# A change to a kernel

A Trainium2 kernel in raw Bass. Each change is traced through the code before it is run; then its result is given, and at the end why.

## The inputs

From the reference program:

~~~python
D_MODEL = 1024
BATCH = 1
SEQ = 512
DEPTH = 2
N_A_LAYERS = DEPTH // 2
N_B_LAYERS = DEPTH - N_A_LAYERS
GLA_HEADS = 4
GLA_DK = D_MODEL // 2 // GLA_HEADS
GLA_DV = D_MODEL // GLA_HEADS
GLA_GATE_RANK = 16
GLA_GATE_NORM = 16.0
GLA_CHUNK = 64
FOX_HEADS = 16
FOX_DH = D_MODEL // FOX_HEADS
FOX_BLOCK = 128
N_EXPERTS = 16
N_GROUPS = 4
EXPERTS_PER_GROUP = N_EXPERTS // N_GROUPS
TOP_K = 2
D_EXPERT = D_MODEL // 2
ALPHA = float((2 * DEPTH) ** 0.25)
BETA = float((8 * DEPTH) ** -0.25)
LN_EPS = 1e-5
RMS_EPS = 1e-6
kernel_name = "yoco_gla_fox_grouped_moe_deepnorm"
_drawn_inputs = setup_inputs
def setup_inputs(seed: int = 0) -> dict:
    key = jax.random.key(seed)
    ks = jax.random.split(key, 24)
    def nrm(k, shape, scale):
        return jax.random.normal(k, shape, jnp.float32) * scale
    HK = GLA_HEADS * GLA_DK
    HV = GLA_HEADS * GLA_DV
    FD = FOX_HEADS * FOX_DH
    s_in = D_MODEL ** -0.5
    x = nrm(ks[0], (BATCH, SEQ, D_MODEL), 1.0)
    gla_w_in = jnp.concatenate([
        nrm(ks[1], (N_A_LAYERS, D_MODEL, 2 * HK), s_in),
        nrm(ks[2], (N_A_LAYERS, D_MODEL, HV), s_in * BETA),
        nrm(ks[3], (N_A_LAYERS, D_MODEL, HV + GLA_GATE_RANK), s_in),
    ], axis=-1)
    gla_w_gk = nrm(ks[4], (N_A_LAYERS, GLA_GATE_RANK, HK), GLA_GATE_RANK ** -0.5)
    gla_b_gk = nrm(ks[5], (N_A_LAYERS, HK), 0.1)
    gla_norm_g = 1.0 + nrm(ks[6], (N_A_LAYERS, GLA_DV), 0.02)
    gla_w_out = nrm(ks[7], (N_A_LAYERS, HV, D_MODEL), (HV ** -0.5) * BETA)
    kv_w = jnp.concatenate([
        nrm(ks[8], (D_MODEL, FD), s_in),
        nrm(ks[9], (D_MODEL, FD), s_in * BETA),
        nrm(ks[10], (D_MODEL, FOX_HEADS), s_in),
    ], axis=-1)
    forget_bias = jax.random.uniform(ks[11], (FOX_HEADS,), jnp.float32, minval=1.0, maxval=4.0)
    fox_w_qg = nrm(ks[12], (N_B_LAYERS, D_MODEL, 2 * FD), s_in)
    fox_w_out = nrm(ks[13], (N_B_LAYERS, FD, D_MODEL), (FD ** -0.5) * BETA)
    router_w = nrm(ks[14], (D_MODEL, N_EXPERTS), s_in)
    router_bias = nrm(ks[15], (N_EXPERTS,), 0.01)
    moe_w_gate = nrm(ks[16], (DEPTH, N_EXPERTS, D_MODEL, D_EXPERT), s_in)
    moe_w_up = nrm(ks[17], (DEPTH, N_EXPERTS, D_MODEL, D_EXPERT), s_in)
    moe_w_down = nrm(ks[18], (DEPTH, N_EXPERTS, D_EXPERT, D_MODEL), (D_EXPERT ** -0.5) * BETA)
    ln_g = 1.0 + nrm(ks[19], (DEPTH, 2, D_MODEL), 0.02)
    ln_b = nrm(ks[20], (DEPTH, 2, D_MODEL), 0.02)
    return {"x": x, "gla_w_in": gla_w_in, "gla_w_gk": gla_w_gk, "gla_b_gk": gla_b_gk,
            "gla_norm_g": gla_norm_g, "gla_w_out": gla_w_out, "kv_w": kv_w,
            "forget_bias": forget_bias, "fox_w_qg": fox_w_qg, "fox_w_out": fox_w_out,
            "router_w": router_w, "router_bias": router_bias, "moe_w_gate": moe_w_gate,
            "moe_w_up": moe_w_up, "moe_w_down": moe_w_down, "ln_g": ln_g, "ln_b": ln_b}
def setup_inputs(seed=0):
    import zlib
    import numpy as np
    out = dict(_drawn_inputs(seed))
    spreads = {}
    factors = {'gla_norm_g': 2.938}
    for name, (base, spread) in spreads.items():
        noise = np.random.default_rng([zlib.crc32(name.encode()), seed]).standard_normal(out[name].shape)
        drawn = base * np.exp(spread * noise) if base else spread * noise
        out[name] = __import__('jax').numpy.asarray(drawn.astype(out[name].dtype))
    for name, factor in factors.items():
        out[name] = (out[name] * factor).astype(out[name].dtype)
    return out
~~~

## The kernel

This version passes the check below. Parts that the changes do not touch are left out, as marked.

~~~python
from contextlib import ExitStack
import concourse.bass as bass
from concourse import mybir
F32 = mybir.dt.float32
F32R = mybir.dt.float32r
BF16 = mybir.dt.bfloat16
I32 = mybir.dt.int32
U32 = mybir.dt.uint32
ALU = mybir.AluOpType
ACT = mybir.ActivationFunctionType
AX = mybir.AxisListType
P = 128
BANK = 512
class Steps:
    def __init__(self, sem):
        self.sem, self.n = sem, 0
    def mark(self, ins):
        self.n += 1
        ins.then_inc(self.sem, 1)
    def settle(self, eng):
        eng.wait_ge(self.sem, self.n)
def yoco_trunk(nc, x, gla_w_in, gla_w_gk, gla_b_gk, gla_norm_g, gla_w_out, kv_w, forget_bias, fox_w_qg,
               fox_w_out, router_w, router_bias, moe_w_gate, moe_w_up, moe_w_down, ln_g, ln_b, out):
    _, S, D = x.shape
    DEPTH, E, _, DE = moe_w_gate.shape
# ... lines 26 to 31 left out
    DH = fox_w_out.shape[1] // H_B
# ... lines 33 to 35 left out
    T = S // P
    TABLES = 6
    K = D // P
# ... lines 39 to 43 left out
    LN_EPS, RMS_EPS, GATE_NORM = 1e-5, 1e-6, 16.0
# ... lines 45 to 83 left out
        L, p = (0, n) if n < fox0 else (1, n - fox0)
        return L, p, 2 * p % PAIRED, (2 * p + 1) % PAIRED
    def released_for(n, high):
        L, p, lo_slot, hi_slot = mix_piece(n)
# ... lines 88 to 91 left out
    with ctx:
        def sb(name, shape, dt=F32):
            return ctx.enter_context(nc.sbuf_tensor(name, shape, dt))
        def sem(name):
            return ctx.enter_context(nc.semaphore(name))
# ... lines 97 to 99 left out
        H = sb("resid", [P, T, D])
        feat_at = -(-nc.sbuf_base // 32) * 32
        hT_hi = sb("featT", [P, K, S], F32R)
        turned = nc.alloc_sbuf_tensor_at("turned", [P, K, S], F32, offset=feat_at)
        hT_lo = ring_r[:, RING - 1, :].rearrange("p (k n) -> p k n", k=K)
        arena_at = -(-nc.sbuf_base // 32) * 32
        arena = sb("arena", [P, 18624])
        hidT_r = nc.alloc_sbuf_tensor_at("hidT_r", [P, 2, BANK], F32R, offset=arena_at + 4 * 5120)
        high_r = nc.alloc_sbuf_tensor_at("high_r", [P, 2, HALF], F32R, offset=arena_at + 4 * 6144)
        xgT_r = nc.alloc_sbuf_tensor_at("xgT_r", [P, 2, 2, D], F32R, offset=arena_at + 4 * 10240)
        ident = sb("ident", [P, P])
        in_chunk = sb("in_chunk", [P, P])
        upto = sb("upto", [P, P])
# ... lines 113 to 119 stand in the diff
        iota_e = sb("iota_e", [P, E])
        row_id = sb("row_id", [P, T])
        pair_no = sb("pair_no", [P, 6 * GROUPS])
        pair_of = sb("pair_of", [P, E, 3])
        counts = sb("counts", [1, E + 1], I32)
        parts = sb("parts", [1, E], I32)
        scan = sb("scan", [1, 2, 8 + E])
        part3 = sb("part3", [1, E])
        carry = sb("carry", [1, 1])
        ln_mv = sb("ln_mv", [P, T, 2])
        ln_bn = sb("ln_bn", [P, T, 2, 6])
        ln_r = sb("ln_r", [P, T, 3])
        half = sb("half", [P, T * H_A])
        tokv = sb("tokv", [P, TABLES, 2], U32)
        tokg = sb("tokg", [P, TABLES])
        cold_rows = sb("cold_rows", [P, 2], U32)
        cold_gate = sb("cold_gate", [P, 1])
        cold_rank = sb("cold_rank", [P, T])
# ... lines 138 to 144 stand in the diff
            for d in dims:
                n *= d
            v = arena[:, off:off + n]
            if len(dims) == 2:
                v = v.rearrange("p (a b) -> p a b", a=dims[0])
            if len(dims) == 3:
                v = v.rearrange("p (a b c) -> p a b c", a=dims[0], b=dims[1])
            return v
        ln_p = at(0, 2, D)
# ... lines 154 to 158 left out
        gr_in, wgk = at(16384, S)[0:RANK + 1, :], at(16896, HK)[0:RANK + 1, :]
        normg = at(17536, DV)
        narrow_raw = at(10240, 3, K * E)
# ... lines 162 to 168 stand in the diff
        gate_a = at(10240, 2, BANK)
        decay_b = at(0, 2, 2, S)
        gate_b = at(2048, 2, S)
# ... lines 172 to 183 left out
        Hp = at(2048, T, D)
# ... lines 185 to 206 left out
        rt = [at(14656 + 64 * n, T, E) for n in range(12)]
# ... lines 208 to 218 left out
        par_loaded, gkw_loaded, wgk_loaded = sem("par_loaded"), sem("gkw_loaded"), sem("wgk_loaded")
        consts, pairs_known = sem("consts"), sem("pairs_known")
        tp_done, tp_act, tp_dve = sem("tp_done"), sem("tp_act"), sem("tp_dve")
        proj_done = sem("proj_done")
        ev_act, ev_dve = sem("ev_act"), sem("ev_dve")
        dve_step, act_step, pool_step = sem("dve_step"), sem("act_step"), sem("pool_step")
        gr_done, gr_ev, z_done, z_min, z_abs, z_ln = (
            sem(n) for n in ("gr_done", "gr_ev", "z_done", "z_min", "z_abs", "z_ln"))
# ... lines 227 to 231 left out
        rms_in, rms_out, normed = sem("rms_in"), sem("rms_out"), sem("normed")
        gated = sem("gated")
        lnp_loaded = sem("lnp_loaded")
# ... lines 235 to 242 stand in the diff
            sem(n) for n in ("rt_logits", "rt_in", "rt_exp", "rt_picked", "rt_ranks", "rt_ready"))
        rt_info, rt_total = sem("rt_info"), sem("rt_total")
        pads_clear = sem("pads_clear")
# ... lines 246 to 252 left out
        c_copy, c_rank, c_hot, c_tbl, c_idx, c_gat, c_xt, c_xe = (
            sem("cold_" + n) for n in ("copy", "rank", "hot", "tbl", "idx", "gathered", "xt", "xt_ev"))
# ... lines 255 to 272 left out
        units = []
# ... lines 274 to 282 left out
        U_GLA_TAIL = len(units)
# ... lines 284 to 293 left out
        U_PAIRS = len(units)
# ... lines 295 to 299 left out
            for m in range(4):
                plan("gb", PIECE_G[half_], 4 * half_ + m, "act")
        U_OUT = len(units)
# ... lines 303 to 308 stand in the diff
            if U_FOX <= u < U_PAIRS:
                return (7, 4, 5, 2, 3, 4, 5, 2)[u - U_FOX]
            return (u - U_PAIRS) % 2 if U_PAIRS <= u < U_OUT else 2 + u % 4
# ... lines 312 to 314 left out
        def ends_piece(u):
            return all(x_[1] != units[u][1] for x_ in units[u + 1:])
        halves_of = [(u, h) for u in range(U_PAIRS + 2, U_OUT) for h in range(2)]
# ... lines 318 to 333 left out
        def taken(u):
            e = units[u][3]
            return (ev_act if e == "act" else ev_dve), sum(1 for x_ in units[:u + 1] if x_[3] == e)
# ... lines 337 to 341 left out
        TP_X, TP_MIX, TP_L0 = 0, [1], 2
# ... lines 343 to 348 left out
        def dealt(v, m):
            return v.rearrange("p (q m) -> p m q", m=m)
        def blocks(v, m):
            return v.rearrange("p (m q) -> p m q", m=m)
# ... lines 353 to 361 left out
        def _(sp):
            for t in range(T):
                sp.dma_start(H[:, t, :], x[0, t * P:(t + 1) * P, :]).then_inc(x_loaded[t], 16)
            def load(slot, src):
                dst = ring[:, slot, :].rearrange("p (k n) -> p k n", k=src.shape[1])
                sp.dma_start(dst, src).then_inc(w_loaded[slot], 16)
            def cols(w, c):
                return w[:, c * BANK:(c + 1) * BANK].rearrange("(k p) n -> p k n", p=P)
            def straight(n0, srcs):
                for m, src in enumerate(srcs):
# ... lines 372 to 374 left out
                    if n in (fox0, fox0 + 1):
                        held = [m for m in range(HALVES) if half_slot(0, m)[0] == mix_piece(n)[2]]
                        sp.wait_ge(half_used, half_count(0, held[-1]))
                    if released_for(n, False):
                        sp.wait_ge(w_free, released_for(n, False))
                    load(mix_piece(n)[2], src)
                    if n == 3:
# ... lines 382 to 387 stand in the diff
                for done in scattered:
                    sp.wait_ge(done, 16 * (SCATTERED // 2) * (L + 1))
                for t in range(T):
                    sp.dma_start(H[:, t, :], sum_rows[t * P:(t + 1) * P, :]).then_inc(sums_loaded[t], 16)
            def experts(L):
                for n in range(HALVES):
                    kind, e = turns[n // 2]
                    h = n % 2
                    if n < 2:
                        sp.wait_ge(w_free, before_moe[L] - 2)
                    elif n < RAW_HALVES:
                        sp.wait_ge(w_free, before_moe[L])
                        if n == 4:
                            sp.wait_ge(last_rows_stored, 32 * (L + 1))
                        if n == 6:
                            sp.wait_ge(gathered[0], 16 * (8 * L + 1))
                    else:
                        sp.wait_ge(half_used, half_count(L, n - RAW_HALVES))
# ... lines 406 to 408 left out
                    ks = src.shape[1] // 2
                    sp.dma_start(ring[:, slot, c].rearrange("p (k f) -> p k f", k=ks),
                                 src[:, h * ks:(h + 1) * ks, :]).then_inc(half_loaded[n % RAW_HALVES], 16)
# ... lines 412 to 418 left out
            for t in range(T - 1):
                sp.wait_ge(ln_ready, 3 * T + t + 1)
                sp.dma_start(out[0][t * P:(t + 1) * P, :], H[:, t, :]).then_inc(stored, 16)
            for p in range(2):
                c = slice(p * BANK, (p + 1) * BANK)
                sp.wait_ge(ln_ready, 4 * T + p)
                sp.dma_start(out[0][(T - 1) * P:T * P, c], H[:, T - 1, c]).then_inc(stored, 16)
            sp.wait_ge(stored, 16 * (T + 1))
        @block.gpsimd
        def _(pool):
# ... lines 429 to 431 left out
            def const(ins):
                n_const[0] += 1
                ins.then_inc(consts, 1)
            def settle():
                pool.wait_ge(consts, n_const[0])
# ... lines 437 to 579 left out
        def _(pe):
# ... lines 581 to 596 left out
            def unit(u, frees=0, ks=range(K)):
                kind, piece, blk, _ = units[u]
                if ks[0] == 0 and bank_before(u) is not None:
                    pe.wait_ge(*taken(bank_before(u)))
                o = ps[:, bank_of(u), :]
                _, _, lo_slot, hi_slot = mix_piece(piece)
                w_hi, w_lo = (ring_r[:, slot, :].rearrange("p (k n) -> p k n", k=K)
                              for slot in (hi_slot, lo_slot))
                first = u == 0 or all(x_[1] != piece for x_ in units[:u])
                for k in ks:
                    if first and k % (K // CHUNKS) == 0:
                        pe.wait_ge(w_low, CHUNKS * piece + k // (K // CHUNKS) + 1)
                    if kind in ("qa", "ka", "qb", "kb", "gb"):
                        f = slice(blk % 4 * P, (blk % 4 + 1) * P)
                        mm = products(o, (w_hi[:, k, f], w_lo[:, k, f]), hT_block(k, slice(0, S)), k)
                    elif kind == "ob":
                        t = blk[1]
                        if u == U_OUT:
                            pe.wait_ge(o_low, k + 1)
                        left = pair_high(k)[:, t * P:(t + 1) * P], o_lo[:, t, k * P:(k + 1) * P]
                        mm = products(o, left, (w_hi[:, k, :], w_lo[:, k, :]), k)
                    else:
                        t = blk[1]
                        mm = products(o, hT_block(k, slice(t * P, (t + 1) * P)), (w_hi[:, k, :], w_lo[:, k, :]), k)
                if ks[-1] == K - 1:
                    mm.then_inc(proj_done, 1)
                    if frees:
                        if u == U_FOX + T - 1:
                            pe.wait_ge(*taken(U_FOX))
                        marker(frees)
            def marker(frees):
                pe.matmul(ps[:, 7, BANK - 2:BANK], ident[:, :], ident[:, 0:2], start=True, stop=True
                          ).then_inc(w_free, frees)
# ... lines 630 to 637 left out
            def tail(L):
                u0, src, _, _ = tails[L]
                for s in range(T):
                    if s == T - 1:
                        pe.wait_ge(o_ev, 4 * H_A)
                    unit(u0 + s, frees=1 if s == T - 1 else 0)
                for s in range(T + 1):
                    if s < T:
                        unit(u0 + T + s, frees=1 if s == T - 1 else 0)
# ... lines 647 to 688 stand in the diff
                pe.wait_ge(rt_picked, L + 1)
                for t in range(T):
                    for s in range(t + 1):
# ... lines 692 to 704 left out
            def sum_next_to_last(t, with_residual=False):
                for b in range(2):
                    for v in (y_hi, y_lo):
                        pe.matmul(ps[:, SUM_BANKS[t][b], :], onehot[:, 0, t * P:(t + 1) * P],
                                  v[:, 0, b * BANK:(b + 1) * BANK], start=v is y_hi and not with_residual, stop=False,
                                  skip_group_check=True)
            def sum_last(t, L):
                for b in range(2):
                    if t == 0:
                        pe.wait_ge(*((y_ev, 2 * E * (L + 1)) if b == 0 else (y_last, L + 1)))
                    pe.matmul(ps[:, SUM_BANKS[t][b], :], onehot[:, 1, t * P:(t + 1) * P].bitcast(F32),
                              yb[:, 1, b * BANK:(b + 1) * BANK], start=False, stop=True,
                              skip_group_check=True).then_inc(summed, 1)
# ... lines 718 to 905 left out
            def chunk_states(h, t):
                if t == 0:
                    if h == 0:
                        pe.wait_ge(*taken(U_GLA_TAIL - 2))
                        pe.wait_ge(*taken(U_GLA_TAIL - 1))
# ... lines 911 to 913 left out
                elif t == 1:
                    if h == 0:
                        pe.wait_ge(*taken(U_GLA_TAIL - 4))
                        pe.wait_ge(*taken(U_GLA_TAIL - 3))
# ... lines 918 to 926 left out
            def head_output(h, t):
# ... lines 928 to 933 left out
                mm = pe.matmul(ps[:, 6 + t % 2, 0:DV], att[h % 2][:, t, :], mix[:, t, h * DV:(h + 1) * DV], start=True,
                               stop=False, skip_group_check=True)
                for c in range(CPT):
                    n = CPT * t + c
                    if n:
                        mm = pe.matmul(ps[c * CH:(c + 1) * CH, 6 + t % 2, 0:DV],
                                       q_a[:, h, n * CH:(n + 1) * CH], states[:, n, :],
# ... lines 941 to 951 stand in the diff
                    attend(0)
                unit(u, frees=1 if u % T == T - 1 else 0)
            for h in range(H_A):
# ... lines 955 to 966 left out
            for t in range(T):
                if t == 0:
                    pe.wait_ge(ln_ready, T + 1)
                    transpose_tile(TP_L0, 0, H)
                    sum_last(T - 1, 0)
                pe.wait_ge(tp_dve, 2 * (4 * TP_L0 + t + 1))
                unit(U_FOX + t, ks=range(K // 2))
                if t < T - 1:
                    pe.wait_ge(ln_ready, T + t + 2)
# ... lines 976 to 990 left out
            def scores(s):
                p, i = divmod(s, T)
                if i == 0:
                    pe.wait_ge(*taken(unit_of("kb", p)))
                    pe.wait_ge(*taken(unit_of("qb", p)))
# ... lines 996 to 1011 left out
            def values(p):
# ... lines 1013 to 1017 left out
                for n in range(T):
                    for a in range(2):
                        c = p * P + a * DH
                        mm = pe.matmul(ps[a * DH:(a + 1) * DH, VALUE, n * P:S], v_b[:, n, c:c + DH],
                                       prob_t[:, a, n, n * P:S], start=n == 0, stop=n == T - 1,
                                       skip_group_check=True)
                mm.then_inc(pv_done, 1)
            unit(U_PAIRS)
            unit(U_PAIRS + 1)
            for s in (ev_act, ev_dve):
                pe.wait_ge(s, sum(1 for x_ in units[:U_PAIRS] if x_[3] == ("act" if s is ev_act else "dve")))
            for s in range(STEPS + 2):
                if s < STEPS:
                    scores(s)
                if s >= 2:
                    turn(s - 2)
                for u, h in step_halves[s]:
                    unit(u, frees=1 if h and ends_piece(u) else 0, ks=range(4 * h, 4 * h + 4))
# ... lines 1036 to 1046 stand in the diff
        @block.scalar
        def _(act):
            own = Steps(act_step)
            w_in = gla_w_in[0]
            raw = [narrow_raw[:, m, :].rearrange("p (k n) -> p k n", k=K) for m in range(2)]
            act.dma_start(raw[0], w_in[:, 2 * HK + 2 * HV:].rearrange("(k p) n -> p k n", p=P)
                          ).then_inc(gkw_loaded, 16)
            act.dma_start(wgk[0:RANK, :], gla_w_gk[0]).then_inc(wgk_loaded, 16)
# ... lines 1055 to 1061 stand in the diff
                              ).then_inc(par_loaded, 16)
                act.dma_start(raw[1], kv_w[:, 2 * D:].rearrange("(k p) n -> p k n", p=P)).then_inc(par_loaded, 16)
            def split_narrow(m):
                if m == 0:
                    act.wait_ge(gkw_loaded, 16)
                else:
                    act.wait_ge(par_loaded, 16 * 5)
                if m == 1:
                    act.wait_ge(gr_done, 1)
                act.copy(gkf[:, :, 0, :], raw[m]).then_inc(par_high, 1)
            def split(n, chunks=range(CHUNKS)):
                L, p, lo_slot, _ = mix_piece(n)
                for q in chunks:
# ... lines 1075 to 1079 left out
                    act.copy(high, w).then_inc(w_high, 1)
            def take_tile(turn, t):
                for kk in range(2):
                    act.wait_ge(tp_done, 8 * turn + 2 * t + kk + 1)
                    act.copy(hT_hi[:, 4 * kk:4 * kk + 4, t * P:(t + 1) * P],
                             ps[:, turn_bank(turn, t, kk), :].rearrange("p (k n) -> p k n", k=4)).then_inc(tp_act, 1)
            def take(u):
# ... lines 1087 to 1091 left out
                if kind == "qa":
                    ins = act.copy(q_a[:, blk, :], src)
                elif kind == "va":
                    ins = act.copy(mix[:, blk[1], blk[0] * BANK:(blk[0] + 1) * BANK], src)
                elif kind == "vb":
                    ins = act.copy(v_b[:, blk[1], blk[0] * BANK:(blk[0] + 1) * BANK], src)
                elif kind == "qb":
                    if blk >= 3:
                        act.wait_ge(sc_done, 8 * (blk - 2))
                    ins = act.mul(kq[:, blk % 3, 1, :], src, -float(DH) ** -0.5)
                elif kind == "gb":
                    if blk >= 2:
                        act.wait_ge(o_gated, blk - 1)
# ... lines 1105 to 1117 stand in the diff
            def tail(L):
                u0, _, gate, func = tails[L]
                out_piece = units[u0 + 8][1]
                def gate_unit(m):
                    u = u0 + m
# ... lines 1123 to 1138 left out
            def router(L):
                act.wait_ge(rt_in, L + 1)
                act.activation(rt[1], rt[0], ACT.Exp).then_inc(rt_exp, 1)
# ... lines 1142 to 1147 left out
                act.copy(total[:, :], ps[0:1, 5, 0:E]).then_inc(rt_total, 1)
            def high_half(L, n):
# ... lines 1150 to 1155 left out
                act.copy(high, w).then_inc(half_high, 1)
            def experts(L):
# ... lines 1158 to 1160 left out
                def take_rows(e):
                    for kk in range(2):
                        act.wait_ge(xt_done, 2 * (E * L + e) + kk + 1)
                        act.copy(xgT[:, e % 2, 0, kk * BANK:(kk + 1) * BANK], ps[:, kk, :]).then_inc(xt_high, 1)
# ... lines 1165 to 1302 left out
            act.activation(chunk_decay, z_t.rearrange("p h (n c) -> p h n c", c=CH)[:, :, :, CH - 1], ACT.Exp,
                           scale=1.0 / GATE_NORM).then_inc(decay_exp, 1)
# ... lines 1305 to 1380 left out
        def _(dve):
            own = Steps(dve_step)
            def do(ins):
                own.mark(ins)
                own.settle(dve)
# ... lines 1386 to 1389 left out
            def split(n, chunks=range(CHUNKS)):
                for q in chunks:
                    dve.wait_ge(w_high, CHUNKS * n + q + 1)
                    w, high, low = split_chunk(n, q)
                    dve.tensor_tensor(low, w, high.bitcast(F32), ALU.subtract).then_inc(w_low, 1)
            def low_half(L, n):
                dve.wait_ge(half_high, half_count(L, n))
                w, high, low = half_views(L, n)
                dve.tensor_tensor(low, w, high.bitcast(F32), ALU.subtract).then_inc(half_low, 1)
            def take_tile(turn, t):
                for kk in range(2):
                    dve.wait_ge(tp_act, 2 * (4 * turn + t) + kk + 1)
                    block = slice(4 * kk, 4 * kk + 4), slice(t * P, (t + 1) * P)
                    dve.tensor_tensor(hT_lo[:, block[0], block[1]],
                                      ps[:, turn_bank(turn, t, kk), :].rearrange("p (k n) -> p k n", k=4),
                                      hT_hi[:, block[0], block[1]].bitcast(F32), ALU.subtract).then_inc(tp_dve, 1)
            def take(u):
# ... lines 1407 to 1411 left out
                if kind == "ka":
                    ins = dve.tensor_copy(k_a[:, blk, :], src)
                elif kind == "va":
                    ins = dve.tensor_copy(mix[:, blk[1], blk[0] * BANK:(blk[0] + 1) * BANK], src)
                elif kind == "vb":
                    ins = dve.tensor_copy(v_b[:, blk[1], blk[0] * BANK:(blk[0] + 1) * BANK], src)
                elif kind == "kb":
                    if blk >= 3:
                        dve.wait_ge(sc_done, 8 * (blk - 2))
                    ins = dve.tensor_copy(kq[:, blk % 3, 0, :], src)
                ins.then_inc(ev_dve, 1)
            def rows_normed(L, order):
                N = 2 * L
                done = []
                for u, p, t in order:
                    dve.wait_ge(proj_done, u + 1)
                    hp = H[:, t, p * BANK:(p + 1) * BANK]
                    dve.scalar_tensor_tensor(out=hp, in0=hp, scalar=ALPHA, in1=ps[:, bank_of(u), :],
                                             op0=ALU.mult, op1=ALU.add).then_inc(ev_dve, 1)
                    dve.wait_ge(*taken(u))
                    own.mark(dve.bn_stats(ln_bn[:, t, p, :], hp))
                    if done:
                        s = done.pop(0)
                        if s < 2:
                            low_half(L, s)
                    if p == 1:
# ... lines 1438 to 1443 stand in the diff
                        if t < T - 1:
# ... lines 1445 to 1452 stand in the diff
                own.settle(dve)
                spread(t)
            def spread(t):
                do(dve.bn_aggr(ln_mv[:, t, :], ln_bn[:, t, :, :].rearrange("p a b -> p (a b)")))
                dve.tensor_scalar(ln_r[:, t, 0:1], ln_mv[:, t, 1:2], LN_EPS, None, ALU.add).then_inc(ln_stats, 1)
            def centre(N, t):
                dve.wait_ge(lnp_loaded, 32 * (N + 1))
                ins = dve.scalar_tensor_tensor(out=H[:, t, :], in0=H[:, t, :], scalar=ln_mv[:, t, 0:1],
                                               in1=ln_p[:, 0, :], op0=ALU.subtract, op1=ALU.mult)
                do(ins)
            def scale(N, t):
                dve.wait_ge(ln_rstd, N * T + t + 1)
                if N % 2:
                    dst, src, shift = H[:, t, :], H[:, t, :], ln_p[:, 1, :]
                else:
                    dst, src, shift = (blocks(Hp[:, t, :], K), dealt(H[:, t, :], K),
                                       dealt(ln_p[:, 1, :], K))
                dve.scalar_tensor_tensor(out=dst, in0=src, scalar=ln_r[:, t, 1:2], in1=shift,
                                         op0=ALU.mult, op1=ALU.add).then_inc(ln_ready, 1)
            def tail(L):
                u0, src, gate, _ = tails[L]
                out_piece = units[u0 + 8][1]
                def gate_heads(m):
                    p, t = units[u0 + m][2]
                    dve.wait_ge(*taken(u0 + m))
                    v = src[:, t, p * BANK:(p + 1) * BANK]
                    dve.tensor_tensor(v, v, gate[:, m % 2, :], ALU.mult).then_inc(gated, 1)
# ... lines 1480 to 1482 left out
                for s in range(T + 1):
                    if s < T:
                        gate_heads(T + s)
                    if s >= 1:
                        take_tile(TP_MIX[L], s - 1)
                split(out_piece + 1)
                rows_normed(L, [(u0 + 8 + 2 * t + p, p, t) for t in range(T) for p in range(2)])
            def take_ids(L, e):
                dve.wait_ge(ids_done, 3 * L + e + 1)
                dve.tensor_scalar(tokv[:, e, :], ps[:, IDS_BANKS[e], 0:2], BIG, None, ALU.add).then_inc(tbl_ev, 1)
            def router(L):
                def over_e(v):
                    return v.unsqueeze(2).to_broadcast([P, T, E])
# ... lines 1496 to 1508 stand in the diff
                do(dve.tensor_tensor(rt[2], over_e(rv[1]), each_t(rbias[:, :], E), ALU.mult))
                do(dve.tensor_tensor(sel, weights, rt[2], ALU.add))
                four = sel.rearrange("p t (g i) -> p (t g) i", i=EPG)
                sums = at(14656 + 64 * 4, T * GROUPS, 6)
                at_pair = 0
                for i in range(EPG - 1):
                    n = EPG - 1 - i
                    own.mark(dve.tensor_tensor(sums[:, :, at_pair:at_pair + n],
                                               four[:, :, i:i + 1].to_broadcast([P, T * GROUPS, n]),
                                               four[:, :, i + 1:EPG], ALU.add))
# ... lines 1519 to 1573 left out
            def experts(L):
# ... lines 1575 to 1595 left out
                for e in range(E + 1):
# ... lines 1597 to 1643 left out
                    if e == E - 1:
                        own.settle(dve)
                        for a in range(2):
                            for t in range(T):
                                ins = dve.tensor_scalar(onehot[:, a, t * P:(t + 1) * P], slot1[:, :],
# ... lines 1649 to 1707 left out
                N = 2 * L + 1
# ... lines 1709 to 1806 left out
            def decay(h):
                b = h % 2
                dve.wait_ge(decay_exp, 3 * (h + 1))
                dve.scalar_tensor_tensor(out=q_a[:, h, :], in0=q_a[:, h, :], scalar=float(DK) ** -0.5,
                                         in1=q_decay[:, b, :], op0=ALU.mult, op1=ALU.mult).then_inc(decayed, 1)
                dve.tensor_tensor(gk[:, h, :], gk[:, h, :], k_a[:, h, :], ALU.mult).then_inc(decayed, 1)
                dve.wait_ge(decayed, 3 * h + 2)
                dve.tensor_tensor(k_a[:, h, :], k_a[:, h, :], k_grow[:, b, :], ALU.mult).then_inc(decayed, 1)
# ... lines 1815 to 1820 left out
            dve.wait_ge(*taken(H_A - 1))
            dve.wait_ge(*taken(2 * H_A - 1))
            decay(0)
            decay(1)
# ... lines 1825 to 1840 stand in the diff
                if h >= 2:
                    dve.wait_ge(kv_done, 4 * (h - 1))
                dve.tensor_copy(k_tok[h % 2].rearrange("p t n -> p (t n)"), ps[:, 0, :]).then_inc(kt_ev, 1)
            def take_scores(h):
# ... lines 1845 to 1847 left out
                mask = in_chunk[:, :].bitcast(U32).unsqueeze(1).to_broadcast([P, T, P])
                dve.copy_predicated(att[h % 2], mask, ps[:, 1, :].rearrange("p (t n) -> p t n", t=T)).then_inc(att_ev, 1)
            dve.wait_ge(consts, 17)
            dve.wait_ge(par_loaded, 16 * 5)
# ... lines 1852 to 1855 left out
            for h in range(H_A):
                for n in range(2 * T - 1):
# ... lines 1858 to 1863 left out
                    else:
                        dve.wait_ge(st_done, 7 * h + n)
                        dve.scalar_tensor_tensor(out=states[:, n + 1, :], in0=states[:, n, :],
                                                 scalar=chunk_decay[:, h, n:n + 1], in1=kv,
                                                 op0=ALU.mult, op1=ALU.add).then_inc(st_done, 1)
# ... lines 1869 to 1878 left out
            dve.tensor_scalar(ssq, ssq, 1.0 / DV, RMS_EPS, ALU.mult, ALU.add).then_inc(rms_in, 1)
# ... lines 1880 to 1963 left out
    T, P = ranks.shape[1], slot1.shape[1]
# ... lines 1965 to 1986 left out
~~~

## The check

Each version is built for the chip and then run in the instruction-level simulator with its race detector on. The run must end, and the outputs must be finite and agree with the reference within bounds. A version can fail by a data race, a semaphore race, a deadlock, NaN or inf, wrong values, a read of memory that it has not written, or a refusal by the build. The simulator fills memory that was never written with NaN and refuses most reads of bytes that still belong to an earlier tile.

## Change 1, to the kernel above

~~~diff
--- before.py
+++ after.py
@@ -113,7 +113,7 @@
         one = sb("one", [P, 1])
         causal = sb("causal", [P, P])
         slot1 = sb("slot1", [P, P])
-        rw = sb("rw", [P, K, E])
+        rw = sb("rw", [P, DEPTH, K, E])
         gkf = sb("gkf", [P, K, 2, RANK], F32R)
         rbias = sb("rbias", [P, E])
         fbias = sb("fbias", [P, H_B])
@@ -138,7 +138,7 @@
         upto_b = sb("upto_b", [P, P], BF16)
         ones_b = sb("ones_b", [P, P], BF16)
         picked_b = sb("picked_b", [P, T, E], BF16)
-        shift_logits = sb("shift_logits", [P, DEPTH, E])
+        shift_logits = sb("shift_logits", [P, 2 * DEPTH, E])
         ps = ctx.enter_context(nc.psum_tensor("ps", [P, 8, BANK], F32))
         def at(off, *dims):
             n = 1
@@ -162,7 +162,9 @@
         shift_w = at(10240 + 3 * K * E, K, E)
         shift_col = at(10240 + 4 * K * E, DEPTH, K)
         shift_prod = at(10240 + 5 * K * E, K, DEPTH, E)
-        shift_sum = at(10240 + 5 * K * E + K * DEPTH * E, DEPTH, E)
+        shift_sum = at(10240 + 5 * K * E + K * DEPTH * E, 2 * DEPTH, E)
+        gain_rows = at(17408, P)[0:DEPTH * K, :]
+        rw_plain = narrow_raw[:, 2, :].rearrange("p (k n) -> p k n", k=K)
         ssq = at(17792, T * H_A)
         rms = at(17808, T * H_A)
         squares = at(17824, DV)
@@ -235,8 +237,8 @@
         ln_stats, ln_rstd, ln_ready = sem("ln_stats"), sem("ln_rstd"), sem("ln_ready")
         shift_loaded, shift_in, shift_done, shift_ready = (
             sem("shift_" + n) for n in ("loaded", "in", "done", "ready"))
-        rows_centred, centred_turned, centred_taken = (
-            sem("rows_centred"), sem("centred_turned"), sem("centred_taken"))
+        rows_centred, rows_turned, rows_taken = (
+            sem("rows_centred"), sem("rows_turned"), sem("rows_taken"))
         first_rows_stored, last_rows_stored = sem("first_rows_stored"), sem("last_rows_stored")
         counted = sem("counted")
         rt_logits, rt_in, rt_exp, rt_picked, rt_ranks, rt_ready = (
@@ -303,6 +305,11 @@
         OUT_ORDER = ((0, 0), (0, 1), (1, 0), (1, 1), (0, 2), (1, 2), (0, 3), (1, 3))
         for p, t in OUT_ORDER:
             plan("ob", fox0 + 8 + p, (p, t), "dve")
+        OUT_UNITS = (U_GLA_TAIL + 8, U_OUT)
+        LOGITS_AFTER = ({m: (m - 1,) for m in range(1, 2 * T)}, {1: (0,), 3: (2, 1), 4: (3,), 5: (4,), 6: (5,), 7: (6,)})
+        def turned_halves(L, t, kk=None):
+            at_m = [m for m in range(2 * T) if units[OUT_UNITS[L] + m][2][1] == t and kk in (None, units[OUT_UNITS[L] + m][2][0])]
+            return 2 * T * L + at_m[-1] + 1
         def unit_of(kind, blk):
             return next(u for u, x_ in enumerate(units) if x_[0] == kind and x_[2] == blk)
         def bank_of(u):
@@ -382,6 +389,10 @@
                         sp.dma_start(shift_w, router_w.rearrange("(q k) n -> q k n", q=P)).then_inc(shift_loaded, 16)
                         for L in range(DEPTH):
                             sp.dma_start(shift_col[:, L, :], ln_b[L, 0:1, :].rearrange("a (q k) -> q (a k)", q=P)
+                                         ).then_inc(shift_loaded, 16)
+                    if n == 5:
+                        for L in range(DEPTH):
+                            sp.dma_start(gain_rows[L * K:(L + 1) * K, :], ln_g[L, 0:1, :].rearrange("a (k p) -> (a k) p", p=P)
                                          ).then_inc(shift_loaded, 16)
             def load_sums(L):
                 sp.wait_ge(cold_end, L + 1)
@@ -647,42 +658,45 @@
                     if s >= 1:
                         pe.wait_ge(gated, 8 * L + T + s)
                         transpose_tile(TP_MIX[L], s - 1, src)
-                for t in range(T):
-                    pe.wait_ge(tp_dve, 2 * (4 * TP_MIX[L] + t + 1))
-                    unit(u0 + 8 + 2 * t)
-                    if t >= 1:
-                        turn_centred(L, t - 1)
-                    unit(u0 + 9 + 2 * t, frees=2 if t == T - 1 else 0)
-                    if t >= 1:
-                        logits(L, t - 1)
+                for m in range(2 * T):
+                    if m % 2 == 0:
+                        pe.wait_ge(tp_dve, 2 * (4 * TP_MIX[L] + m // 2 + 1))
+                    out_unit(L, u0 + 8, m)
                 entry_end(L)
+            def out_unit(L, u0, m):
+                unit(u0 + m, ks=range(K // 2))
+                if m:
+                    turn_rows_half(L, u0, m - 1)
+                unit(u0 + m, frees=2 if m == 2 * T - 1 else 0, ks=range(K // 2, K))
+                for n in LOGITS_AFTER[L].get(m, ()):
+                    logits_half(L, u0, n)
             def idle_products(n, bank):
                 for _ in range(n):
                     pe.matmul(ps[:, bank, :], high_arena[:, 0, 0:P], high_arena[:, 0, 0:BANK], start=True, stop=True)
             def entry_end(L):
                 pe.wait_ge(half_high, half_count(L, 0))
                 idle_products(4, 7)
-                turn_centred(L, T - 1)
+                turn_rows_half(L, OUT_UNITS[L], 2 * T - 1)
                 idle_products(2, 7)
-                logits(L, T - 1)
-            def turn_centred(L, t):
-                pe.wait_ge(rows_centred, T * L + t + 1)
-                if L == 0 and t == 0:
+                logits_half(L, OUT_UNITS[L], 2 * T - 1)
+            def turn_rows_half(L, u0, m):
+                kk, t = units[u0 + m][2]
+                pe.wait_ge(*taken(u0 + m))
+                if L == 0 and m == 0:
                     pe.wait_ge(tp_dve, 2 * T * (TP_MIX[0] + 1))
-                for kk in range(2):
-                    if L or t:
-                        pe.wait_ge(centred_taken, 2 * (T * L + t) - 1 + kk)
-                    for j in range(4):
-                        mm = pe.transpose(ps[:, kk, j * P:(j + 1) * P],
-                                          H[:, t, (4 * kk + j) * P:(4 * kk + j + 1) * P], ident[:, :])
-                    mm.then_inc(centred_turned, 1)
-            def logits(L, t):
-                for k in range(K):
-                    if k % 4 == 0:
-                        pe.wait_ge(centred_taken, 2 * (T * L + t) + k // 4 + 1)
+                if m >= 2:
+                    pe.wait_ge(rows_taken, 2 * T * L + m - 1)
+                for j in range(4):
+                    mm = pe.transpose(ps[:, m % 2, j * P:(j + 1) * P],
+                                      H[:, t, (4 * kk + j) * P:(4 * kk + j + 1) * P], ident[:, :])
+                mm.then_inc(rows_turned, 1)
+            def logits_half(L, u0, m):
+                kk, t = units[u0 + m][2]
+                pe.wait_ge(rows_taken, 2 * T * L + m + 1)
+                for k in range(4 * kk, 4 * kk + 4):
                     mm = pe.matmul(ps[:, 6, t * E:(t + 1) * E], turned[:, k, t * P:(t + 1) * P],
-                                   rw[:, k, :], start=k == 0, stop=k == K - 1)
-                if t == T - 1:
+                                   rw[:, L, k, :], start=k == 0, stop=k == K - 1, skip_group_check=True)
+                if m == 2 * T - 1:
                     mm.then_inc(rt_logits, 1)
             def router(L):
                 idle_products(20, 4)
@@ -941,11 +955,17 @@
                                        start=False, stop=True, skip_group_check=True)
                 mm.then_inc(o_done, 1)
             for u in range(2 * H_A, U_GLA_TAIL):
+                if u == U_GLA_TAIL - 4:
+                    pe.wait_ge(shift_loaded, 16 * (2 * DEPTH + 1))
+                    pe.wait_ge(z_min, T)
+                    pe.wait_ge(z_abs, T)
+                    pe.transpose(ps[:, 6, P:P + DEPTH * K], gain_rows, ident[0:DEPTH * K, 0:DEPTH * K]
+                                 ).then_inc(shift_done, 1)
                 if u == U_GLA_TAIL - 2:
                     pe.wait_ge(shift_in, 1)
                     pe.wait_ge(z_min, T)
                     pe.wait_ge(z_abs, T)
-                    pe.matmul(ps[:, 6, 0:DEPTH * E], one[:, :].to_broadcast([P, P]),
+                    pe.matmul(ps[:, 6, 0:2 * DEPTH * E], one[:, :].to_broadcast([P, P]),
                               shift_sum.rearrange("p a e -> p (a e)"), start=True, stop=True).then_inc(shift_done, 1)
                 if u == U_GLA_TAIL - 1:
                     turn_keys(0)
@@ -1036,11 +1056,7 @@
                 if s in value_step:
                     values(value_step.index(s))
             for m in range(8):
-                unit(U_OUT + m, frees=2 if m == 7 else 0)
-                if m in (3, 4, 6):
-                    turn_centred(1, (3, 4, 6).index(m))
-                if m in (5, 6, 7):
-                    logits(1, m - 5)
+                out_unit(1, U_OUT, m)
             entry_end(1)
             router(1)
             experts(1)
@@ -1055,7 +1071,7 @@
             act.dma_start(wgk[RANK:RANK + 1, :], gla_b_gk).then_inc(wgk_loaded, 16)
             def load_parameters():
                 act.dma_start(normg, gla_norm_g.to_broadcast([P, DV])).then_inc(par_loaded, 16)
-                act.dma_start(rw[:, :, :], router_w.rearrange("(k p) n -> p k n", p=P)).then_inc(par_loaded, 16)
+                act.dma_start(rw_plain, router_w.rearrange("(k p) n -> p k n", p=P)).then_inc(par_loaded, 16)
                 act.dma_start(rbias[:, :], router_bias.rearrange("(a e) -> a e", a=1).to_broadcast([P, E])
                               ).then_inc(par_loaded, 16)
                 act.dma_start(fbias[:, :], forget_bias.rearrange("(a e) -> a e", a=1).to_broadcast([P, H_B])
@@ -1105,13 +1121,15 @@
                     ins = act.activation(gate_b[:, blk % 2, :], src, ACT.Tanh, scale=0.5)
                 ins.then_inc(ev_act, 1)
             def take_normed(L):
-                for t in range(T):
-                    for kk in range(2):
-                        act.wait_ge(centred_turned, 2 * (T * L + t) + kk + 1)
-                        act.copy(turned[:, 4 * kk:4 * kk + 4, t * P:(t + 1) * P],
-                                 ps[:, kk, :].rearrange("p (k n) -> p k n", k=4)).then_inc(centred_taken, 1)
-                    if t < T - 1:
-                        scale_residual(L, t)
+                for m in range(2 * T):
+                    kk, t = units[OUT_UNITS[L] + m][2]
+                    act.wait_ge(rows_turned, 2 * T * L + m + 1)
+                    act.copy(turned[:, 4 * kk:4 * kk + 4, t * P:(t + 1) * P],
+                             ps[:, m % 2, :].rearrange("p (k n) -> p k n", k=4)).then_inc(rows_taken, 1)
+                    if L == 0 and kk == 0 and t:
+                        scale_residual(L, t - 1)
+                    if L == 1 and m in (3, 4, 6):
+                        scale_residual(L, (3, 4, 6).index(m))
             def scale_residual(L, t):
                 act.wait_ge(ln_ready, 2 * L * T + t + 1)
                 act.mul(dealt(H[:, t, :], K), blocks(Hp[:, t, :], K), ALPHA).then_inc(h_scaled, 1)
@@ -1438,6 +1456,7 @@
                         own.settle(dve)
                         spread(t)
                         dve.wait_ge(lnp_loaded, 32 * (N + 1))
+                        dve.wait_ge(rows_turned, turned_halves(L, t))
                         dve.scalar_tensor_tensor(out=H[:, t, :], in0=H[:, t, :], scalar=ln_mv[:, t, 0:1],
                                                  in1=ln_p[:, 0, :], op0=ALU.subtract, op1=ALU.mult
                                                  ).then_inc(rows_centred, 1)
@@ -1445,8 +1464,18 @@
                             dve.wait_ge(rows_centred, T * L + t + 1)
                             scale(N, t)
                         done.append(t)
-                dve.wait_ge(rows_centred, T * L + T)
-                scale(N, T - 1)
+            def scale_last(N, part):
+                c, t = slice(part * P // 2, (part + 1) * P // 2), T - 1
+                dve.wait_ge(ln_rstd, N * T + T)
+                if part:
+                    own.settle(dve)
+                ins = dve.scalar_tensor_tensor(out=blocks(Hp[:, t, :], K)[:, :, c], in0=dealt(H[:, t, :], K)[:, :, c],
+                                               scalar=ln_r[:, t, 1:2], in1=dealt(ln_p[:, 1, :], K)[:, :, c],
+                                               op0=ALU.mult, op1=ALU.add)
+                if part == 0:
+                    own.mark(ins)
+                else:
+                    ins.then_inc(ln_ready, 1)
             def statistics(N, t):
                 for p in range(2):
                     own.mark(dve.bn_stats(ln_bn[:, t, p, :], H[:, t, p * BANK:(p + 1) * BANK]))
@@ -1496,13 +1525,17 @@
                 def each_t(v, n):
                     return v.unsqueeze(1).to_broadcast([P, T, n])
                 logits = rt[11]
+                do(dve.tensor_tensor(rt[9], over_e(ln_mv[:, :, 0]), each_t(shift_logits[:, DEPTH + L, :], E), ALU.mult))
+                dve.wait_ge(rows_centred, T * L + T)
+                scale_last(2 * L, 0)
                 dve.wait_ge(rt_logits, L + 1)
                 dve.wait_ge(ln_rstd, 2 * L * T + T)
-                do(dve.tensor_tensor(logits, ps[:, 6, 0:T * E].rearrange("p (t e) -> p t e", t=T),
-                                     over_e(ln_r[:, :, 1]), ALU.mult))
+                do(dve.tensor_tensor(logits, ps[:, 6, 0:T * E].rearrange("p (t e) -> p t e", t=T), rt[9], ALU.subtract))
+                do(dve.tensor_tensor(logits, logits, over_e(ln_r[:, :, 1]), ALU.mult))
                 do(dve.tensor_tensor(logits, logits, each_t(shift_logits[:, L, :], E), ALU.add))
                 do(dve.tensor_reduce(rv[0], logits, AX.X, ALU.max))
                 dve.tensor_tensor(rt[0], logits, over_e(rv[0]), ALU.subtract).then_inc(rt_in, 1)
+                scale_last(2 * L, 1)
                 dve.wait_ge(rt_exp, L + 1)
                 weights, sel = rt[1], rt[3]
                 do(dve.tensor_reduce(rv[1], weights, AX.X, ALU.add))
@@ -1825,16 +1858,22 @@
             decay(2)
             split(gla0 + 4)
             decay(3)
-            dve.wait_ge(shift_loaded, 16 * (DEPTH + 1))
+            dve.wait_ge(shift_loaded, 16 * (2 * DEPTH + 1))
+            dve.wait_ge(par_loaded, 16 * 5)
+            dve.wait_ge(shift_done, 1)
+            gains = ps[:, 6, P:P + DEPTH * K].rearrange("p (a k) -> p a k", a=DEPTH)
             for L in range(DEPTH):
                 own.mark(dve.tensor_tensor(shift_prod[:, :, L, :], shift_w,
                                            shift_col[:, L, :].unsqueeze(2).to_broadcast([P, K, E]), ALU.mult))
+                own.mark(dve.tensor_tensor(rw[:, L, :, :], rw_plain,
+                                           gains[:, L, :].unsqueeze(2).to_broadcast([P, K, E]), ALU.mult))
             own.settle(dve)
-            dve.tensor_reduce(shift_sum, shift_prod.rearrange("p k a e -> p a e k"), AX.X, ALU.add
+            do(dve.tensor_reduce(shift_sum[:, DEPTH:, :], rw[:, :, :, :].rearrange("p a k e -> p a e k"), AX.X, ALU.add))
+            dve.tensor_reduce(shift_sum[:, 0:DEPTH, :], shift_prod.rearrange("p k a e -> p a e k"), AX.X, ALU.add
                               ).then_inc(shift_in, 1)
             take(U_GLA_TAIL - 4)
-            dve.wait_ge(shift_done, 1)
-            dve.tensor_copy(shift_logits[:, :, :], ps[:, 6, 0:DEPTH * E].rearrange("p (a e) -> p a e", a=DEPTH)
+            dve.wait_ge(shift_done, 2)
+            dve.tensor_copy(shift_logits[:, :, :], ps[:, 6, 0:2 * DEPTH * E].rearrange("p (a e) -> p a e", a=2 * DEPTH)
                             ).then_inc(shift_ready, 1)
             def take_keys(h):
                 dve.wait_ge(kt_done, h + 1)
~~~

### Trace

1. The hunks, in order.
 - `rw` becomes `[P, DEPTH, K, E]`; `shift_logits` and `shift_sum` double.
 - New views: `gain_rows` at 17408, and `rw_plain` in slot 2 of `narrow_raw`.
 - The `centred_*` semaphores become `rows_turned` and `rows_taken`; tables `OUT_UNITS`, `LOGITS_AFTER`, `turned_halves` appear.
 - sp: two gain DMAs at `n == 5`.
 - pe: `out_unit`, `turn_rows_half`, `logits_half`, on banks 0, 1 and 6; a gain transpose into bank 6; a wider shift matmul.
 - act: `rw_plain` load; `take_normed` in halves.
 - dve: a wait before centring, `scale_last`, new router arithmetic, and `rw` scaled by the gains.

2. Space. `rw` grows 512 bytes per partition and `shift_logits` 128. In the arena, K*E = 128, so `rw_plain` is 10496..10624 and `shift_w` starts at 10624. `shift_prod` is 10880..11136 and `shift_sum` 11136..11200. `gain_rows` is 17408..17536, between `wgk` (ends 17408) and `normg` (starts 17536). `gate_a` (10240..11264) overlaps the first group. ACT fills it from tail units, which PE issues after the shift matmul at U_GLA_TAIL-2. Other arena views are left out; no printed view collides.

3. Can the gain load arrive before PE needs it? `shift_loaded` gets 1 + 2 + 2 increments = 80, and both waiters ask `16 * (2 * DEPTH + 1)` = 80. With q, k, v units of 4 + 4 + 8, U_GLA_TAIL = 16 and PE waits before u = 12. By then pieces 0 to 2 have been freed. sp issues the gain loads after the load of piece 5, into slot `10 % PAIRED`. The value of `PAIRED` is left out. If 5, slot 0 was last the high slot of piece 2, freed at u = 11. If 4, slot 2 belongs to piece 3, freed at u = 15, which would be a cycle.

4. The printed lines bear on that number. `released_for(n, high)` separates high from low release, which matters only if a piece's two slots had different earlier owners, as under an odd count. `hT_lo` takes slot RING-1. The two fp32 rows of 16 KiB and the 74496-byte arena leave about six 16 KiB ring slots under the roughly 208 KiB the Trainium skill's SBUF page calls usable, so five for weights. `n < 2` waiting for `before_moe[L] - 2` fits one free slot beside four held by the output pieces. The `held` test for only fox0 and fox0+1 fits 4 somewhat better. Five is likelier, and no cycle is established.

5. The gain transpose: `gain_rows` [16, 128] fp32 with a 16x16 identity gives [128, 16] in bank 6, columns 128..144. Row L*K+k, column p is `ln_g[L, 0, k*P+p]`, so `gains[p, L, k]` matches `rw_plain` in `(k p) n`. PE waits `z_min` and `z_abs`, the guards the shift matmul already had. dve waits `shift_done` 1, multiplies, settles, reduces, then increments `shift_in`. PE writes bank 6 again only after `shift_in`, and dve reads after `shift_done` 2. PE and dve are therefore never together in that bank.

6. Does `par_loaded` 80 cover `rw_plain`? It is one of the five DMAs there, so the full count means it landed. The call position of `load_parameters` is left out.

7. GLA tail, aliasing: `turned` occupies the bytes of `hT_hi`, and L = 0 output units still read those. m = 0 is (0, 0): its transpose comes after k 0..3 of unit 1, the second reader of tile 0. ACT then writes k 0..3 of tile 0 only. Unit 1's k 4..7 read the other half, overwritten only after m = 1 is transposed inside unit 2. The Trainium skill's TensorE page says matmuls complete in program order, so `rows_turned` covers those reads. m = 7 turns in `entry_end`, after everything.

8. Banks 0 and 1: turn m >= 2 waits `rows_taken` at 8L+m-1, which is the copy of m-2. For L = 0, m = 0 waits `tp_dve` 16, so the mix transposes have left. For L = 1, could a `gb` result still sit in bank 0? The first unit waits `o_low` through 8 in its two halves before turn 0 runs in unit 1, so all eight gated pairs are finished.

9. H: turn m waits `taken(u0+m)`, the residual sum. dve centres only after `turned_halves`. For L = 0 that gives 2, 4, 6, 8; for L = 1 it gives 11, 12, 14, 16. Is that a cycle? At L = 1, dve has summed m = 2 and waits 11. PE turns m = 2 inside unit 3, whose bank needs no later dve work, and `rows_taken` 9 is ACT's m = 0. At t = 1, 12 comes inside unit 4, whose bank was unit 0's. At t = 3, 16 comes in `entry_end`, after `half_high`, which old `entry_end` also awaited before ACT's last take. Nothing closes a loop.

10. ACT's residual: L = 0 scales t-1 at m = 2, 4, 6, when tile t-1 is already finishing on dve. L = 1 scales 0, 1, 2 after m = 3, 4, 6; each `ln_ready` (9, 10, 11) needs turns up to 11, 12 and 14, all ready by those points.

11. Logit flags in bank 6: could one `start` wipe another group? On L = 1 the order is 0, 2, 1, 3, 4, 5, 6, 7, so tile 0 has both halves before tile 1 starts. The PSUM page says `first_mm` clears the whole bank's bits but not its data, so finished tiles stay. L = 0 is 0 to 7 in tile order. m = 3 of L = 1 asks `rows_taken` 11 for index 2, already turned in unit 3.

12. Arithmetic: (sum of h·g·w minus mean times sum of g·w) times rstd, plus sum of b·w. `shift_sum[:, DEPTH:]` sums k and the ones matmul sums partitions. This equals the old centred form, in fp32.

13. `scale_last`: each part covers 64 of 128 q columns. Part 0 follows the `rows_centred` wait and is marked; part 1 settles first, so its `ln_ready` covers both. It runs before the `rt_exp` wait, so an ACT waiting on `ln_ready` is served. The early `rt[9]` write follows `rows_turned` 8 or 16, after every output matmul.

14. The riskiest new access is ACT's overwrite of `hT_hi` inside a unit, closed by the half-split `unit(u0 + m, ks=range(K // 2))` ahead of the turn. The residual doubt is the gain load behind piece 5, where `PAIRED` is not printed. No fault follows from the printed lines, so the forecast is a pass.

Verdict before the run: it passes the check (chance of passing: 66 in 100).

### Result

The version passed the check. It also gave the right result on a Trainium2 chip.

## Why change 1 passed

A near version failed with a data race:

~~~text
RaceCondition: Single-core race (core 0)
READ(arena) without proper synchronization with prior op WRITE(arena) which is DVE instruction #194, but this READ is only synchronized with DVE instructions through #193.
Prior Instruction I-10230 : DVE TensorTensor out=[dt.float32@arena_set+15232:[[18624, 128], [1, 64]]] in=[dt.float32@ln_mv_set:[[8, 128], [2, 4], [0, 16]], dt.float32@shift_logits_set+32:[[64, 128], [0, 4], [1, 16]]] op=AluOpType.mult  update:S[dve_step]++1
[cut]
~~~

From that version to this one:

~~~diff
--- before.py
+++ after.py
@@ -307,4 +307,5 @@
             plan("ob", fox0 + 8 + p, (p, t), "dve")
         OUT_UNITS = (U_GLA_TAIL + 8, U_OUT)
+        LOGITS_AFTER = ({m: (m - 1,) for m in range(1, 2 * T)}, {1: (0,), 3: (2, 1), 4: (3,), 5: (4,), 6: (5,), 7: (6,)})
         def turned_halves(L, t, kk=None):
             at_m = [m for m in range(2 * T) if units[OUT_UNITS[L] + m][2][1] == t and kk in (None, units[OUT_UNITS[L] + m][2][0])]
@@ -668,6 +669,6 @@
                     turn_rows_half(L, u0, m - 1)
                 unit(u0 + m, frees=2 if m == 2 * T - 1 else 0, ks=range(K // 2, K))
-                if m:
-                    logits_half(L, u0, m - 1)
+                for n in LOGITS_AFTER[L].get(m, ()):
+                    logits_half(L, u0, n)
             def idle_products(n, bank):
                 for _ in range(n):
@@ -1525,5 +1526,5 @@
                     return v.unsqueeze(1).to_broadcast([P, T, n])
                 logits = rt[11]
-                own.mark(dve.tensor_tensor(rt[9], over_e(ln_mv[:, :, 0]), each_t(shift_logits[:, DEPTH + L, :], E), ALU.mult))
+                do(dve.tensor_tensor(rt[9], over_e(ln_mv[:, :, 0]), each_t(shift_logits[:, DEPTH + L, :], E), ALU.mult))
                 dve.wait_ge(rows_centred, T * L + T)
                 scale_last(2 * L, 0)
~~~

The easiest place to break is the router's new product. `rt[9]` is written on the Vector engine, and the `ALU.subtract` a few lines later reads it on the same engine. Between them stand `dve.wait_ge(rows_centred, T * L + T)`, `scale_last(2 * L, 0)`, `rt_logits` and `ln_rstd`. None of these waits counts the product: `rows_centred` is raised by the centring before it, and `scale_last` with `part == 0` only marks. What keeps it right is `do(dve.tensor_tensor(rt[9], ...))`, because `do` marks and then settles on `dve_step`.

The near version had `own.mark` there. Its message names the write: `arena_set+15232` is 14656 + 64·9, and `shift_logits_set+32` is `DEPTH + L` = 2 at L = 0, times 16. It updates `dve_step`, but the read is covered only through #193. The reader is cut off; among the printed lines only the subtract reads those bytes before the next settle.

The rule is the checker's, as the message states it: a read must be synchronized with the write. The Trainium skill's VectorE page agrees that a Vector read-after-write needs more than program order. It also measures that one intervening Vector op removes the stale read, and `scale_last` is such an op, so harm on a chip from this race alone is doubtful; it was not run.

The trace in hindsight. The forecast was right. Steps 7 to 9 and 11 carry the pass: the half-split units, the turn waits (2, 4, 6, 8 and 11, 12, 14, 16, recounted) and the tile order of the logits. That order is the near version's other difference: there the halves ran 0, 1, 2 at L = 1, so by the PSUM page's rule tile 1's `start` would clear tile 0's bits and half 2 would overwrite the sum of half 0. The message does not report this second fault. Step 13 looked at `rt[9]` but only for the write's place after the output matmuls; it never asked what orders the later subtract after that write, so the near version's fault was not closed. Steps 3 and 4 rested on the left-out `PAIRED`, and step 4 guessed five; the pass shows that no cycle exists, not the number itself. Steps 2, 6 and 8 also leaned on left-out arena views, call positions and the `o_low` lines.

To carry over. When a change computes a Vector operand early and reads it several instructions later, check that some wait between the two covers the producing instruction, by its own increment or by that of a later Vector compute instruction, or that an explicit drain stands there; waits on earlier increments, or a mark without a settle, do not.
